# A change to a kernel

A Trainium2 kernel in Tile for eight cores. Each change is traced through the code before it is run; then its result is given, and at the end why.

## The inputs

From the reference program:

~~~python
D_MODEL = 1024
BATCH = 1
SEQ = 1024
DEPTH = 1
D_BRANCH = D_MODEL
N_BRANCH = 3
CONV_K = 31
HGRN_HEAD = 128
HGRN_HEADS = D_BRANCH // HGRN_HEAD
HGRN_CHUNK = 64
FOX_HEAD = 64
FOX_HEADS = D_BRANCH // FOX_HEAD
Q_BLOCK = 128
EPS = 1e-6
SPLIT_SIZES = (D_BRANCH, D_BRANCH, D_BRANCH,
               D_BRANCH, D_BRANCH, D_BRANCH, D_BRANCH,
               D_BRANCH, D_BRANCH, D_BRANCH, D_BRANCH, FOX_HEADS,
               N_BRANCH * D_MODEL)
N_IN = sum(SPLIT_SIZES)
kernel_name = 'hybrid_conv_hgrn2_fox_gated'
_drawn_inputs = setup_float32
def setup_float32(seed: int = 0) -> dict:
    key = jax.random.key(0)
    ks = jax.random.split(key, 15)
    nrm = jax.random.normal
    return {
        'x': nrm(ks[0], (BATCH, SEQ, D_MODEL), jnp.float32),
        'norm_g': 1.0 + 0.02 * nrm(ks[1], (DEPTH, D_MODEL), jnp.float32),
        'w_in': nrm(ks[2], (DEPTH, D_MODEL, N_IN), jnp.float32) * D_MODEL ** -0.5,
        'conv_w': nrm(ks[3], (DEPTH, CONV_K, D_BRANCH), jnp.float32) * CONV_K ** -0.5,
        'conv_b': 0.02 * nrm(ks[4], (DEPTH, D_BRANCH), jnp.float32),
        'conv_ln_g': 1.0 + 0.02 * nrm(ks[5], (DEPTH, D_BRANCH), jnp.float32),
        'conv_ln_b': 0.02 * nrm(ks[6], (DEPTH, D_BRANCH), jnp.float32),
        'hgrn_lb_logits': 0.5 * nrm(ks[7], (DEPTH, D_BRANCH), jnp.float32),
        'hgrn_norm_g': 1.0 + 0.02 * nrm(ks[8], (DEPTH, D_BRANCH), jnp.float32),
        'fox_f_bias': 2.0 + 0.1 * nrm(ks[9], (DEPTH, FOX_HEADS), jnp.float32),
        'fox_qn_g': 1.0 + 0.02 * nrm(ks[10], (DEPTH, FOX_HEAD), jnp.float32),
        'fox_kn_g': 1.0 + 0.02 * nrm(ks[11], (DEPTH, FOX_HEAD), jnp.float32),
        'w_branch': nrm(ks[12], (DEPTH, N_BRANCH, D_BRANCH, D_MODEL), jnp.float32) * D_BRANCH ** -0.5,
        'w_out': nrm(ks[13], (DEPTH, D_MODEL, D_MODEL), jnp.float32) * (0.5 * D_MODEL ** -0.5),
    }
def setup_float32(seed=0):
    import zlib
    import numpy as np
    out = dict(_drawn_inputs(seed))
    spreads = {}
    factors = {'norm_g': 8.0,
     'conv_b': 32.439,
     'conv_ln_g': 48.739,
     'conv_ln_b': 48.325,
     'hgrn_norm_g': 37.629,
     'fox_f_bias': 8.0,
     'fox_qn_g': 8.0,
     'fox_kn_g': 8.0}
    for name, (base, spread) in spreads.items():
        noise = np.random.default_rng([zlib.crc32(name.encode()), seed]).standard_normal(out[name].shape)
        drawn = base * np.exp(spread * noise) if base else spread * noise
        out[name] = __import__('jax').numpy.asarray(drawn.astype(out[name].dtype))
    for name, factor in factors.items():
        out[name] = (out[name] * factor).astype(out[name].dtype)
    return out
def setup_inputs():
    return {k: jnp.asarray(v).astype(jnp.bfloat16) for k, v in setup_float32(0).items()}
~~~

## The kernel

This version passes the check below.

~~~python
import concourse.bass as bass
from concourse import mybir
dt = mybir.dt
AF = mybir.ActivationFunctionType
ALU = mybir.AluOpType
AX = mybir.AxisListType
ET = mybir.EngineType
GROUP = [list(range(8))]
B16 = dt.bfloat16
F32 = dt.float32
ALL = ("core_a", "core_b", "hbm")
OFF = dict(a_val=0, a_glu=1024, a_gate=2048, b_q=3072, b_f=4096, b_i=5120, b_gate=6144,
           c_q=7168, c_k=8192, c_v=9216, c_gate=10240, c_f=11264, merge=11280)
def input_shard_spec():
    return {
        "x": (None, ALL, None),
        "conv_w": (None, None, ALL),
        "conv_b": (None, ALL),
        "conv_ln_g": (None, ALL),
        "conv_ln_b": (None, ALL),
        "hgrn_norm_g": (None, ALL),
        "fox_f_bias": (None, ALL),
    }
def kernel(tc, ins, outs):
    nc = tc.nc
    with tc.sbuf_pool(name="cst", bufs=1) as cst, \
            tc.sbuf_pool(name="wk", bufs=2) as wkp, tc.psum_pool(name="ps", bufs=1) as ps:
        pid = nc.sync.partition_id()
        with tc.manual_schedule(engines={ET.SP}):
            body(tc, nc, ins, outs, pid, cst, wkp, ps)
def body(tc, nc, ins, outs, pid, cst, wkp, ps):
    V, S, G, PE, SY = nc.vector, nc.scalar, nc.gpsimd, nc.tensor, nc.sync
    w_d = ins["w_in"][0]
    wk = w_d.rearrange("(k p) n -> p k n", p=128)
    out = outs[0]
    def mm():
        return ps.tile([128, 512], F32, name="mm", tag="mm", bufs=6)
    def tt():
        return ps.tile([128, 8, 128], B16, name="tt", tag="tt", bufs=2)
    TAGS = dict(yp="w_b_f", yct="w_b_q", ysq="w_c_q", zz="w_b_gate", ya="w_a_glu", A="w_a_val", yb="w_a_gate", yc="w_c_gate",
                KT="w_c_k", Sb="thg", yaT="uph", ybT="k1", ycT="q0", mixT="FP", mix="f", gth="W", junk="sga", h="sgb", E2="wtok")
    for n in ("wm0", "wm1", "wm2", "wb0", "wb1", "wb2", "wo", "full"):
        TAGS[n] = "big"
    def sb(shape, d, name):
        tag = TAGS.get(name, name)
        return cst.tile(shape, d, name=name, tag=tag, bufs=4 if tag == "big" else 1)
    def w4(name, shape=(128, 512)):
        return wkp.tile(list(shape), F32, name=name, tag="w4", bufs=4)
    def w2(name, shape=(128, 512)):
        return wkp.tile(list(shape), B16, name=name, tag="w2", bufs=5)
    xown = sb([128, 1024], B16, "xown")
    SY.dma_start(out=xown[:], in_=ins["x"][0])
    ones = sb([128, 128], B16, "ones")
    G.memset(ones[:], 1.0)
    idm = sb([128, 128], B16, "idm")
    G.affine_select(out=idm[:], in_=ones[:], pattern=[[-1, 128]], compare_op=ALU.is_equal, fill=0.0, base=0, channel_multiplier=1)
    vecs = sb([16, 128], B16, "vecs")
    V.memset(vecs[:], 0.0)
    S.dma_start(out=vecs[0:8], in_=ins["norm_g"].rearrange("a (k d) -> (a k) d", k=8))
    for r, n in enumerate(("conv_ln_g", "conv_ln_b", "hgrn_norm_g")):
        S.dma_start(out=vecs[8 + r:9 + r], in_=ins[n][:, :])
    for c in range(2):
        S.dma_start(out=vecs[11:12, 64 * c:64 * c + 64], in_=ins["fox_qn_g"][:, :])
        S.dma_start(out=vecs[12:13, 64 * c:64 * c + 64], in_=ins["fox_kn_g"][:, :])
    wts = {}
    def load_w(n):
        t = sb([128, 8, 128], B16, "w_" + n)
        SY.dma_start(out=t[:], in_=wk[:, :, bass.ds(pid * 128 + OFF[n], 128)])
        wts[n] = t
    for n in ("a_glu", "a_val", "b_f"):
        load_w(n)
    mhalf = sb([128, 8], F32, "mhalf")
    V.memset(mhalf[:], -0.5)
    epst = sb([128, 2], F32, "epst")
    V.memset(epst[:, 0:1], 1e-6)
    V.memset(epst[:, 1:2], 4e-6)
    ss = sb([128, 4], F32, "ss")
    junk = sb([128, 1024], B16, "junk")
    S.activation(junk[:], xown[:], AF.Square, scale=1.0 / 32, accum_out=ss[:, 0:1])
    V.tensor_scalar(out=ss[:, 1:2], in0=ss[:, 0:1], scalar1=1e-6, scalar2=None, op0=ALU.add)
    G.tensor_tensor(out=ss[:, 2:3], in0=ss[:, 1:2], in1=mhalf[:, 0:1], op=ALU.pow)
    h = sb([128, 1024], B16, "h")
    V.tensor_scalar(out=h[:], in0=xown[:], scalar1=ss[:, 2:3], scalar2=None, op0=ALU.mult)
    vT_ps = tt()
    PE.transpose(vT_ps[:, 0, 0:16], vecs[:], idm[0:16, 0:16])
    vT = sb([128, 16], F32, "vT")
    V.tensor_copy(vT[:], vT_ps[:, 0, 0:16])
    gT = vT[:, 0:8]
    hown = [sb([128, 4, 128], B16, "hown%d" % j) for j in range(2)]
    hT = [sb([128, 8, 4, 128], B16, "hT%d" % j) for j in range(2)]
    for j in range(2):
        p = tt()
        for k in range(4):
            PE.transpose(p[:, k], h[:, 512 * j + 128 * k:512 * j + 128 * k + 128], idm[:])
        V.tensor_tensor(out=hown[j][:], in0=p[:, 0:4], in1=gT[:, 4 * j:4 * j + 4].unsqueeze(2).to_broadcast([128, 4, 128]), op=ALU.mult)
    with tc.collective(replica_groups=GROUP, shared_outs=[hT[0][:], hT[1][:]], sems=2) as cc:
        incs = [cc.remote_dma_broadcast_einops(hT[j][:], hown[j][:], remote_sem=cc.sems[j], repeat="R p k t -> S p R k t") for j in range(2)]
        for j in range(2):
            cc.wait_inc(cc.sems[j], incs[j], acquire=[hT[j][:]])
    load_w("b_q")
    wtok = sb([128, 8, 258], B16, "wtok")
    SY.dma_start(out=wtok[:, :, 0:128], in_=wk[:, :, bass.ds(pid * 128 + OFF["b_i"], 128)])
    SY.dma_start(out=wtok[:, :, 128:256], in_=wk[:, :, bass.ds(pid * 128 + OFF["c_v"], 128)])
    SY.dma_start(out=wtok[:, :, 256:258], in_=wk[:, :, bass.ds(pid * 2 + OFF["c_f"], 2)])
    fb = sb([128, 2], B16, "fb")
    S.dma_start(out=fb[:], in_=ins["fox_f_bias"][:, :].to_broadcast([128, 2]))
    for n in ("c_q", "c_k"):
        load_w(n)
    cwd = sb([128, 4, 4, 32], B16, "cwd")
    V.memset(cwd[:], 0.0)
    cb4 = sb([128, 4], B16, "cb4")
    for q in range(4):
        S.dma_start(out=cwd[32 * q:32 * q + 31, :, q, :], in_=ins["conv_w"][0].rearrange("t (g c) -> t g c", g=4))
        S.dma_start(out=cb4[32 * q:32 * q + 32, :], in_=ins["conv_b"].rearrange("o (g c) -> (o c) g", g=4))
    for n in ("a_gate", "b_gate", "c_gate"):
        load_w(n)
    onef = sb([128, 128], F32, "onef")
    V.memset(onef[:], 1.0)
    trif = sb([128, 128], F32, "trif")
    G.affine_select(out=trif[:], in_=onef[:], pattern=[[1, 128]], compare_op=ALU.is_ge, fill=0.0, base=0, channel_multiplier=-1)
    negm = sb([128, 128], B16, "negm")
    zer = sb([128, 128], B16, "zer")
    V.memset(zer[:], 0.0)
    G.affine_select(out=negm[:], in_=zer[:], pattern=[[-1, 128]], compare_op=ALU.is_ge, fill=-1e30, base=0, channel_multiplier=1)
    b2 = sb([128, 2], B16, "b2")
    V.memset(b2[:], 0.0)
    V.memset(b2[0:64, 0:1], 1.0)
    V.memset(b2[64:128, 1:2], 1.0)
    i64 = sb([128, 64], dt.int16, "i64")
    G.memset(i64[:], 1)
    HS = [2, 4, 8, 16, 32, 64]
    masks = {}
    mE = sb([128, 64], dt.int16, "mE")
    G.affine_select(out=mE[:], in_=i64[:], pattern=[[-2, 64]], compare_op=ALU.is_equal, fill=0.0, base=0, channel_multiplier=1)
    mO = sb([128, 64], dt.int16, "mO")
    G.affine_select(out=mO[:], in_=i64[:], pattern=[[-2, 64]], compare_op=ALU.is_ge, fill=0.0, base=0, channel_multiplier=1)
    G.affine_select(out=mO[:], in_=mO[:], pattern=[[2, 64]], compare_op=ALU.is_ge, fill=0.0, base=1, channel_multiplier=-1)
    for H in HS:
        nb = 64 // H
        m = sb([128, 64], dt.int16, "msk%d" % H)
        mv = m[:].rearrange("p (n h) -> p n h", h=H)
        G.affine_select(out=mv, in_=i64[:].rearrange("p (n h) -> p n h", h=H), pattern=[[-2 * H, nb], [0, H]], compare_op=ALU.is_ge, fill=0.0, base=0, channel_multiplier=1)
        G.affine_select(out=mv, in_=mv, pattern=[[2 * H, nb], [0, H]], compare_op=ALU.is_ge, fill=0.0, base=H - 1, channel_multiplier=-1)
        masks[H] = m
    E = sb([128, 16, 128], B16, "E")
    G.tensor_tensor(out=E[:], in0=idm[:, 0:16].unsqueeze(2).to_broadcast([128, 16, 128]), in1=idm[:, 32:48].unsqueeze(2).to_broadcast([128, 16, 128]), op=ALU.add)
    hg = sb([128, 4], F32, "hg")
    V.tensor_scalar(out=hg[:, 0:2], in0=vT[:, 8:10], scalar1=0.5, scalar2=None, op0=ALU.mult)
    V.tensor_scalar(out=hg[:, 2:3], in0=vT[:, 10:11], scalar1=0.5, scalar2=None, op0=ALU.mult)
    gqk = sb([128, 1], F32, "gqk")
    V.tensor_tensor(out=gqk[:], in0=vT[:, 11:12], in1=vT[:, 12:13], op=ALU.mult)
    V.tensor_scalar(out=gqk[:], in0=gqk[:], scalar1=0.125, scalar2=None, op0=ALU.mult)
    def hrhs(k, hf):
        return hT[k // 4][:, 4 * hf:4 * hf + 4, k % 4, :]
    def proj(n, hf, ev):
        p = mm()
        for k in range(8):
            PE.matmul(p[:], lhsT=wts[n][:, k], rhs=hrhs(k, hf), start=k == 0, stop=k == 7)
        ev(p, slice(512 * hf, 512 * hf + 512), hf)
    uph = sb([128, 4, 256], B16, "uph")
    thg = sb([128, 1024], B16, "thg")
    U = sb([128, 4, 264], B16, "U")
    V.memset(U[:, :, 0:8], 0.0)
    def ev_glu(p, sl, hf):
        S.activation(thg[:, sl], p[:], AF.Tanh, scale=0.5)
    def ev_val(p, sl, hf):
        V.scalar_tensor_tensor(out=uph[:, :, 128 * hf:128 * hf + 128].rearrange("p q u -> p u q"), in0=thg[:, sl].rearrange("p (u q) -> p u q", q=4), scalar=1.0,
                               in1=p[:].rearrange("p (u q) -> p u q", q=4), op0=ALU.add, op1=ALU.mult)
    pgv = [(n, hf, mm()) for n in ("a_glu", "a_val") for hf in range(2)]
    for j in range(2):
        for n, hf, p in pgv:
            for k in range(4 * j, 4 * j + 4):
                PE.matmul(p[:], lhsT=wts[n][:, k], rhs=hrhs(k, hf), start=k == 0, stop=k == 7)
            if j == 1:
                (ev_glu if n == "a_glu" else ev_val)(p, slice(512 * hf, 512 * hf + 512), hf)
    for q in range(4):
        for g in range(4):
            SY.dma_start(out=U[32 * q:32 * q + 32, g, 8:264], in_=uph[32 * g:32 * g + 32, q, :])
    wm, wb = [], []
    def load_big(name, src):
        t = sb([128, 8, 1024], B16, name)
        for k in range(0, 8, 2):
            SY.dma_start(out=t[:, k:k + 2], in_=src[128 * k:128 * k + 256].rearrange("(k p) n -> p k n", p=128))
        return t
    for b in range(3):
        wm.append(load_big("wm%d" % b, w_d[:, OFF["merge"] + 1024 * b:OFF["merge"] + 1024 * b + 1024]))
    wb.append(load_big("wb0", ins["w_branch"][0, 0]))
    f = sb([128, 1024], F32, "f")
    k1 = sb([128, 1024], B16, "k1")
    q0 = sb([128, 1024], B16, "q0")
    Qs = sb([128, 1024], B16, "Qs")
    Ks = sb([128, 1024], B16, "Ks")
    def ev_f(p, sl, hf):
        th = w4("thf")
        S.activation(th[:], p[:], AF.Tanh, scale=0.5)
        V.tensor_scalar(out=f[:, sl], in0=th[:], scalar1=0.5, scalar2=0.5, op0=ALU.mult, op1=ALU.add)
        V.tensor_scalar(out=k1[:, sl], in0=th[:], scalar1=-0.5, scalar2=0.5, op0=ALU.mult, op1=ALU.add)
    def ev_silu2(dst):
        def fn(p, sl, hf):
            th = w2("ths")
            S.activation(th[:], p[:], AF.Tanh, scale=0.5)
            V.scalar_tensor_tensor(out=dst[:, sl], in0=th[:], scalar=1.0, in1=p[:], op0=ALU.add, op1=ALU.mult)
        return fn
    for hf in range(2):
        proj("b_f", hf, ev_f)
    for hf in range(2):
        proj("b_q", hf, ev_silu2(q0))
    sel = sb([128, 36], B16, "sel")
    for q in range(4):
        G.affine_select(out=sel[32 * q:32 * q + 32], in_=ones[32 * q:32 * q + 32, 0:36], pattern=[[1, 36]], compare_op=ALU.is_equal, fill=0.0, base=-30 - q, channel_multiplier=1)
    i32 = sb([128, 32], B16, "i32")
    for q in range(4):
        G.tensor_copy(i32[32 * q:32 * q + 32], idm[32 * q:32 * q + 32, 32 * q:32 * q + 32])
    W = sb([128, 144, 32], B16, "W")
    Tt = sb([128, 144], B16, "Tt")
    def conv_w():
        pT = mm()
        for g in range(4):
            PE.matmul(pT[:, 36 * g:36 * g + 36], lhsT=cwd[:, g].rearrange("p q c -> p (q c)"), rhs=sel[:], start=True, stop=True)
        V.tensor_copy(Tt[:], pT[:, 0:144])
        G.tensor_tensor(out=W[:], in0=Tt[:].unsqueeze(2).to_broadcast([128, 144, 32]), in1=i32[:].unsqueeze(1).to_broadcast([128, 144, 32]), op=ALU.mult)
    vb = sb([128, 8, 128], B16, "vb")
    vc = sb([128, 8, 128], B16, "vc")
    fl = sb([128, 8, 2], F32, "fl")
    def tokv(i):
        p = mm()
        for k in range(8):
            PE.matmul(p[:, 0:258], lhsT=hT[k // 4][:, i, k % 4, :], rhs=wtok[:, k], start=k == 0, stop=k == 7)
        S.activation(vb[:, i], p[:, 0:128], AF.Copy)
        S.activation(vc[:, i], p[:, 128:256], AF.Copy)
        V.tensor_tensor(out=fl[:, i], in0=p[:, 256:258], in1=fb[:], op=ALU.add)
    A = sb([128, 8, 128], B16, "A")
    G.memset(A[:], 0.0)
    q0v = q0[:].rearrange("p (c t two) -> p c t two", c=8, two=2)
    Av = A[:].rearrange("p c (t two) -> p c t two", two=2)
    ksv = Ks[:].rearrange("p (n two) -> p n two", two=2)
    k1v = k1[:].rearrange("p (n two) -> p n two", two=2)
    fv = f[:].rearrange("p (n two) -> p n two", two=2)
    LP = {}
    def lad_even():
        p = mm()
        for c in range(8):
            PE.matmul(p[:, 64 * c:64 * c + 64], lhsT=k1[:, 128 * c:128 * c + 128], rhs=q0v[:, c, :, 0], start=True, stop=True)
        G.tensor_tensor(out=ksv[:, :, 0], in0=k1v[:, :, 0], in1=fv[:, :, 1], op=ALU.mult)
        G.tensor_copy(ksv[:, :, 1], k1v[:, :, 1])
        V.tensor_tensor(out=Qs[:], in0=q0[:], in1=f[:], op=ALU.mult)
        V.copy_predicated(Av[:, :, :, 0], mE[:].unsqueeze(1).to_broadcast([128, 8, 64]), p[:].rearrange("p (c t) -> p c t", c=8))
    def up(H, PL, npl):
        pv2 = PL[:].rearrange("p (n two) -> p n two", two=2)
        n2 = npl // 2
        qv_ = Qs[:].rearrange("p (n two h) -> p n two h", two=2, h=H)
        kv_ = Ks[:].rearrange("p (n two h) -> p n two h", two=2, h=H)
        nPL = sb([128, n2], F32, "PL%d" % (2 * H))
        V.tensor_tensor(out=nPL[:], in0=pv2[:, :, 0], in1=pv2[:, :, 1], op=ALU.mult)
        if H >= 2:
            G.tensor_tensor(out=kv_[:, :, 0, :], in0=kv_[:, :, 0, :], in1=pv2[:, :, 1].unsqueeze(2).to_broadcast([128, n2, H]), op=ALU.mult)
        V.tensor_tensor(out=qv_[:, :, 1, :], in0=qv_[:, :, 1, :], in1=pv2[:, :, 0].unsqueeze(2).to_broadcast([128, n2, H]), op=ALU.mult)
        return nPL, n2
    def lad_odd():
        p = mm()
        for c in range(8):
            PE.matmul(p[:, 64 * c:64 * c + 64], lhsT=Ks[:, 128 * c:128 * c + 128], rhs=q0v[:, c, :, 1], start=True, stop=True)
        LP[2] = up(1, f, 1024)
        V.copy_predicated(Av[:, :, :, 1], mO[:].unsqueeze(1).to_broadcast([128, 8, 64]), p[:].rearrange("p (c t) -> p c t", c=8))
    def lad(H):
        qc = Qs[:].rearrange("p (c n two h) -> p c n two h", c=8, two=2, h=H)
        Ah = A[:].rearrange("p c (n two h) -> p c n two h", two=2, h=H)
        nbk = 64 // H
        p = mm()
        for c in range(8):
            PE.matmul(p[:, 64 * c:64 * c + 64].rearrange("p (n h) -> p n h", h=H), lhsT=Ks[:, 128 * c:128 * c + 128], rhs=qc[:, c, :, 1, :], start=True, stop=True)
        LP[2 * H] = up(H, *LP[H])
        pv = p[:].rearrange("p (c n h) -> p c n h", c=8, h=H)
        mk = masks[H][:].rearrange("p (n h) -> p n h", h=H)
        V.copy_predicated(Ah[:, :, :, 1, :], mk.unsqueeze(1).to_broadcast([128, 8, nbk, H]), pv)
    Qa = [sb([128, 1024], B16, "Qa%d" % hd) for hd in range(2)]
    Ka = [sb([128, 1024], B16, "Ka%d" % hd) for hd in range(2)]
    G.memset(Qa[0][64:128], 1.0)
    G.memset(Qa[1][0:64], 1.0)
    raws = {}
    stq = ps.tile([128, 512], F32, name="mm", tag="mm", bufs=6)
    def ev_qk(a):
        def fn(p, sl, hf):
            raw = wkp.tile([128, 512], F32, name="raw", tag="raw", bufs=4)
            S.activation(raw[:], p[:], AF.Copy)
            sq = w2("sqqk")
            G.tensor_tensor(out=sq[:], in0=raw[:], in1=raw[:], op=ALU.mult)
            raws[a, hf] = raw, sq
        return fn
    def qk_stats(a, hf):
        sq = raws[a, hf][1]
        for i4 in range(4):
            PE.matmul(stq[:, 0:32].rearrange("p (a h i) -> p a h i", a=2, h=2)[:, a, :, 4 * hf + i4], lhsT=sq[:, 128 * i4:128 * i4 + 128], rhs=b2[:], start=True, stop=True)
    la = sb([128, 16], F32, "la")
    lsn = sb([128, 8, 2], F32, "lsn")
    rqk = sb([128, 32], F32, "rqk")
    ST2 = sb([128, 128], B16, "ST2")
    V.memset(ST2[:], 0.0)
    STT2 = sb([128, 128], B16, "STT2")
    def small_logs():
        flf = fl[:].rearrange("p a b -> p (a b)")
        V.scalar_tensor_tensor(out=la[:], in0=flf, scalar=-1.0, in1=flf, op0=ALU.mult, op1=ALU.min)
        S.activation(la[:], la[:], AF.Exp)
        S.activation(la[:], la[:], AF.Ln, bias=1.0)
        S.activation(rqk[:], stq[:, 0:32], AF.Ln, scale=1.0 / 64, bias=epst[:, 0:1])
        S.activation(rqk[:], rqk[:], AF.Exp, scale=-0.5)
        V.tensor_copy(ST2[:, 0:32], rqk[:])
        V.tensor_tensor(out=ST2[:, 32:64], in0=rqk[:], in1=ST2[:, 0:32], op=ALU.subtract)
        V.tensor_scalar(out=lsn[:].rearrange("p a b -> p (a b)"), in0=flf, scalar1=0.0, scalar2=None, op0=ALU.min)
        V.tensor_tensor(out=lsn[:].rearrange("p a b -> p (a b)"), in0=la[:], in1=lsn[:].rearrange("p a b -> p (a b)"), op=ALU.subtract)
    E2l = []
    def mk_E2():
        E2 = sb([128, 2, 8, 128], B16, "E2")
        ida = idm[:, 0:32].rearrange("p (a h i) -> p a h i", a=2, h=2)
        idb = idm[:, 32:64].rearrange("p (a h i) -> p a h i", a=2, h=2)
        for a in range(2):
            for hd in range(2):
                G.tensor_tensor(out=E2[:, a, :, 64 * hd:64 * hd + 64], in0=ida[:, a, hd].unsqueeze(2).to_broadcast([128, 8, 64]),
                                in1=idb[:, a, hd].unsqueeze(2).to_broadcast([128, 8, 64]), op=ALU.add)
        E2l.append(E2)
    def qk_apply_t():
        pS = tt()
        PE.transpose(pS[:, 0], ST2[:], idm[:])
        V.tensor_copy(STT2[:], pS[:, 0])
    def qk_apply(a, hf):
        p = mm()
        for i4 in range(4):
            PE.matmul(p[:, 128 * i4:128 * i4 + 128], lhsT=E2l[0][:, a, 4 * hf + i4], rhs=STT2[:], start=True, stop=True)
        raw = raws[a, hf][0]
        sl = slice(512 * hf, 512 * hf + 512)
        for hd in range(2):
            ps_ = slice(64 * hd, 64 * hd + 64)
            if a == 0:
                V.scalar_tensor_tensor(out=Qa[hd][ps_, sl], in0=raw[ps_], scalar=gqk[ps_], in1=p[ps_], op0=ALU.mult, op1=ALU.mult)
            else:
                V.tensor_tensor(out=Ka[hd][ps_, sl], in0=raw[ps_], in1=p[ps_], op=ALU.mult)
    lex = sb([128, 8, 2], F32, "lex")
    nF = sb([128, 8, 2], F32, "nF")
    FP = sb([128, 8, 128], B16, "FP")
    G.memset(FP[:], 0.0)
    def fcum1():
        V.memset(lex[:, 0], 0.0)
        for i in range(1, 8):
            V.tensor_tensor(out=lex[:, i], in0=lex[:, i - 1], in1=lsn[:, i - 1], op=ALU.add)
        pF = mm()
        PE.matmul(pF[:, 0:16], lhsT=trif[:], rhs=lsn[:].rearrange("p a b -> p (a b)"), start=True, stop=False)
        PE.matmul(pF[:, 0:16], lhsT=onef[:], rhs=lex[:].rearrange("p a b -> p (a b)"), start=False, stop=True)
        V.tensor_copy(nF[:].rearrange("p a b -> p (a b)"), pF[:, 0:16])
        for part in range(3):
            for hd in range(2):
                col = part + (64 if hd == 0 else 0)
                V.tensor_copy(FP[:, :, col], nF[:, :, hd])
                if part < 2:
                    V.tensor_tensor(out=nF[:, :, hd], in0=nF[:, :, hd], in1=FP[:, :, col], op=ALU.subtract)
    def fcum2():
        for hf in range(2):
            p = mm()
            for i in range(4):
                PE.matmul(p[:, 128 * i:128 * i + 128], lhsT=FP[:, 4 * hf + i], rhs=idm[:], start=True, stop=True)
            sl = slice(512 * hf, 512 * hf + 512)
            S.activation(Ka[0][64:128, sl], p[64:128], AF.Copy)
            S.activation(Ka[1][0:64, sl], p[0:64], AF.Copy)
    sg = {n: sb([128, 1024], B16, "sg" + n) for n in "abc"}
    yp = sb([128, 4, 256], B16, "yp")
    yct = sb([128, 4, 256], B16, "yct")
    def conv(gg):
        p = mm()
        for g2 in range(2):
            g = 2 * gg + g2
            for m in range(9):
                PE.matmul(p[:, 256 * g2:256 * g2 + 256], lhsT=W[:, 36 * g + 4 * m:36 * g + 4 * m + 4, :].rearrange("p a c -> p (a c)"),
                          rhs=U[:, g, 8 - m:264 - m], start=m == 0, stop=m == 8)
        for g2 in range(2):
            g = 2 * gg + g2
            S.activation(yp[:, g], p[:, 256 * g2:256 * g2 + 256], AF.Identity, scale=0.5, bias=cb4[:, g:g + 1])
            for q in range(4):
                SY.dma_start(out=yct[32 * g:32 * g + 32, q, :], in_=yp[32 * q:32 * q + 32, g, :])
    yf = yct[:].rearrange("p q u -> p (q u)")
    ysq = sb([128, 1024], B16, "ysq")
    st = sb([128, 16], F32, "st")
    sta = sb([128, 8, 16], F32, "sta")
    STT = sb([128, 128], B16, "STT")
    ST = sb([128, 128], B16, "ST")
    V.memset(ST[:], 0.0)
    def conv_stats():
        S.activation(ysq[:], yf, AF.Square)
        pst = mm()
        for i in range(8):
            PE.matmul(pst[:, i:i + 1], lhsT=yf[:, 128 * i:128 * i + 128], rhs=ones[:, 0:1], start=True, stop=True)
            PE.matmul(pst[:, 8 + i:9 + i], lhsT=ysq[:, 128 * i:128 * i + 128], rhs=ones[:, 0:1], start=True, stop=True)
        V.tensor_copy(st[:], pst[:, 0:16])
        with tc.collective(replica_groups=GROUP, shared_outs=[sta[:]], sems=1) as cc:
            inc = cc.remote_dma_broadcast_einops(sta[:], st[:], remote_sem=cc.sems[0], repeat="R p f -> S p R f")
            cc.wait_inc(cc.sems[0], inc, acquire=[sta[:]])
    def conv_stats2():
        tot = sb([128, 16], F32, "tot")
        V.tensor_reduce(out=tot[:], in_=sta[:].rearrange("p r f -> p f r"), axis=AX.X, op=ALU.add)
        V.tensor_scalar(out=tot[:], in0=tot[:], scalar1=1.0 / 1024, scalar2=None, op0=ALU.mult)
        var = sb([128, 8], F32, "var")
        V.tensor_tensor(out=var[:], in0=tot[:, 0:8], in1=tot[:, 0:8], op=ALU.mult)
        V.tensor_tensor(out=var[:], in0=tot[:, 8:16], in1=var[:], op=ALU.subtract)
        V.tensor_scalar(out=var[:], in0=var[:], scalar1=0.0, scalar2=1e-6, op0=ALU.max, op1=ALU.add)
        rn = sb([128, 16], F32, "rn")
        G.tensor_tensor(out=rn[:, 0:8], in0=var[:], in1=mhalf[:], op=ALU.pow)
        V.scalar_tensor_tensor(out=rn[:, 8:16], in0=tot[:, 0:8], scalar=-1.0, in1=rn[:, 0:8], op0=ALU.mult, op1=ALU.mult)
        V.tensor_copy(ST[:, 0:16], rn[:])
        V.tensor_tensor(out=ST[:, 32:48], in0=rn[:], in1=ST[:, 0:16], op=ALU.subtract)
    def conv_t():
        pS = tt()
        PE.transpose(pS[:, 0], ST[:], idm[:])
        V.tensor_copy(STT[:], pS[:, 0])
    ya = sb([128, 1024], B16, "ya")
    zz = sb([128, 4, 256], B16, "zz")
    def conv_apply(hf):
        pr, pn = mm(), mm()
        for i in range(4):
            PE.matmul(pr[:, 128 * i:128 * i + 128], lhsT=E[:, 4 * hf + i], rhs=STT[:], start=True, stop=True)
            PE.matmul(pn[:, 128 * i:128 * i + 128], lhsT=E[:, 8 + 4 * hf + i], rhs=STT[:], start=True, stop=True)
        sl = slice(512 * hf, 512 * hf + 512)
        z1 = w4("z1")
        V.tensor_tensor(out=z1[:], in0=yf[:, sl], in1=pr[:], op=ALU.mult)
        z2 = w4("z2")
        V.tensor_tensor(out=z2[:], in0=z1[:], in1=pn[:], op=ALU.add)
        th = w2("thz")
        S.activation(th[:], z2[:], AF.Tanh, scale=hg[:, 0:1], bias=hg[:, 1:2])
        z3 = w2("z3")
        V.tensor_scalar(out=z3[:], in0=z2[:], scalar1=vT[:, 8:9], scalar2=vT[:, 9:10], op0=ALU.mult, op1=ALU.add)
        V.scalar_tensor_tensor(out=zz[:].rearrange("p q u -> p (q u)")[:, sl], in0=th[:], scalar=1.0, in1=z3[:], op0=ALU.add, op1=ALU.mult)
        if hf == 1:
            V.scalar_tensor_tensor(out=ya[:].rearrange("p (u q) -> p u q", q=4), in0=zz[:].rearrange("p q u -> p u q"), scalar=0.25,
                                   in1=sg["a"][:].rearrange("p (u q) -> p u q", q=4), op0=ALU.mult, op1=ALU.mult)
    def a2a(src, name):
        dst = sb([128, 8, 128], B16, name)
        with tc.collective(replica_groups=GROUP, shared_outs=[dst[:]], sems=1) as cc:
            inc = cc.remote_dma_broadcast_einops(dst[:], src[:].rearrange("p (s t) -> p s t", s=8), remote_sem=cc.sems[0], rearrange="R p S f -> S p R f")
            cc.wait_inc(cc.sems[0], inc, acquire=[dst[:]])
        return dst
    KT = sb([128, 8, 128], B16, "KT")
    Sb = sb([128, 8, 128], B16, "Sb")
    Sf = [sb([128, 128], F32, "Sf%d" % i) for i in range(2)]
    yb = sb([128, 1024], B16, "yb")
    def st_t():
        pK = tt()
        for c in range(8):
            PE.transpose(pK[:, c], Ks[:, 128 * c:128 * c + 128], idm[:])
        S.activation(KT[:], pK[:], AF.Copy)
    def st_kv(hf):
        PL = LP[128][0]
        p = mm()
        cs = [c for c in range(4 * hf, 4 * hf + 4) if c < 7]
        for c in cs:
            PE.matmul(p[:, 128 * (c % 4):128 * (c % 4) + 128], lhsT=KT[:, c], rhs=vb[:, c], start=True, stop=True)
        for c in cs:
            dst = Sf[c % 2]
            if c == 0:
                V.tensor_copy(dst[:], p[:, 0:128])
            else:
                V.scalar_tensor_tensor(out=dst[:], in0=Sf[(c + 1) % 2][:], scalar=PL[:, c:c + 1], in1=p[:, 128 * (c % 4):128 * (c % 4) + 128], op0=ALU.mult, op1=ALU.add)
            S.activation(Sb[:, c + 1], dst[:], AF.Copy)
    oss = sb([128, 24], F32, "oss")
    on = sb([128, 8, 128], B16, "on")
    def st_out(hf):
        po = mm()
        for c4 in range(4):
            c = 4 * hf + c4
            o = po[:, 128 * c4:128 * c4 + 128]
            PE.matmul(o, lhsT=A[:, c], rhs=vb[:, c], start=True, stop=c == 0)
            if c > 0:
                PE.matmul(o, lhsT=Qs[:, 128 * c:128 * c + 128], rhs=Sb[:, c], start=False, stop=True)
        jk = w2("osq")
        for c4 in range(4):
            S.activation(jk[:, 128 * c4:128 * c4 + 128], po[:, 128 * c4:128 * c4 + 128], AF.Square, accum_out=oss[:, 4 * hf + c4:4 * hf + c4 + 1])
        o4 = slice(4 * hf, 4 * hf + 4)
        V.tensor_scalar(out=oss[:, 8 + 4 * hf:12 + 4 * hf], in0=oss[:, o4], scalar1=1.0 / 128, scalar2=4e-6, op0=ALU.mult, op1=ALU.add)
        G.tensor_tensor(out=oss[:, 16 + 4 * hf:20 + 4 * hf], in0=oss[:, 8 + 4 * hf:12 + 4 * hf], in1=mhalf[:, 0:4], op=ALU.pow)
        V.tensor_tensor(out=on[:, o4], in0=po[:].rearrange("p (c v) -> p c v", c=4), in1=oss[:, 16 + 4 * hf:20 + 4 * hf].unsqueeze(2).to_broadcast([128, 4, 128]), op=ALU.mult)
    def st_fin():
        pT2 = tt()
        for c in range(8):
            PE.transpose(pT2[:, c], on[:, c], idm[:])
        V.scalar_tensor_tensor(out=yb[:].rearrange("p (c t) -> p c t", c=8), in0=pT2[:], scalar=hg[:, 2:3], in1=sg["b"][:].rearrange("p (c t) -> p c t", c=8), op0=ALU.mult, op1=ALU.mult)
    yc = sb([128, 1024], B16, "yc")
    nm = sb([128, 8, 2, 2], F32, "nm")
    den = sb([128, 8, 2, 2], F32, "den")
    Ps, PTs, pvs = {}, {}, {}
    def att_a(i, hd):
        L = 128 * (i + 1)
        pieces = [(0, min(L, 512))] + ([(512, L)] if L > 512 else [])
        sp = []
        qs = Qa[hd][:, 128 * i:128 * i + 128]
        for pi, (c0, c1) in enumerate(pieces):
            s = mm()
            last = c1 == L
            e = c1 - 128 if last else c1
            if e > c0:
                PE.matmul(s[:, 0:e - c0], lhsT=qs, rhs=Ka[hd][:, c0:e], start=True, stop=True)
            if last:
                PE.matmul(s[:, e - c0:c1 - c0], lhsT=qs, rhs=Ka[hd][:, e:c1], start=True, stop=False)
                PE.matmul(s[:, e - c0:c1 - c0], lhsT=idm[:], rhs=negm[:], start=False, stop=True)
            V.tensor_reduce(out=nm[:, i, hd, pi:pi + 1], in_=s[:, 0:c1 - c0], axis=AX.X, op=ALU.max, negate=True)
            sp.append(s)
        if len(pieces) == 2:
            V.tensor_tensor(out=nm[:, i, hd, 0:1], in0=nm[:, i, hd, 0:1], in1=nm[:, i, hd, 1:2], op=ALU.min)
        P = wkp.tile([128, 1024], B16, name="P", bufs=3)
        for pi, (c0, c1) in enumerate(pieces):
            S.activation(P[:, c0:c1], sp[pi][:, 0:c1 - c0], AF.Exp, bias=nm[:, i, hd, 0:1], accum_out=den[:, i, hd, pi:pi + 1])
        if len(pieces) == 2:
            V.tensor_tensor(out=den[:, i, hd, 0:1], in0=den[:, i, hd, 0:1], in1=den[:, i, hd, 1:2], op=ALU.add)
        V.reciprocal(den[:, i, hd, 0:1], den[:, i, hd, 0:1])
        Ps[i, hd] = P
    def att_b(i, hd):
        pt = tt()
        for j in range(i + 1):
            PE.transpose(pt[:, j], Ps[i, hd][:, 128 * j:128 * j + 128], idm[:])
        PT = wkp.tile([128, 8, 128], B16, name="PT", bufs=3)
        V.tensor_copy(PT[:, 0:i + 1], pt[:, 0:i + 1])
        PTs[i, hd] = PT
    yqs = {}
    def att_c(i, hd):
        pv = mm()
        for j in range(i + 1):
            PE.matmul(pv[:, 0:64], lhsT=PTs[i, hd][:, j], rhs=vc[:, j, 64 * hd:64 * hd + 64], start=j == 0, stop=j == i)
        if hd == 0:
            yqs[i] = wkp.tile([128, 128], B16, name="yq", bufs=3)
        V.tensor_scalar(out=yqs[i][:, 64 * hd:64 * hd + 64], in0=pv[:, 0:64], scalar1=den[:, i, hd, 0:1], scalar2=0.5, op0=ALU.mult, op1=ALU.mult)
    def att_d(i):
        pq = tt()
        PE.transpose(pq[:, 0], yqs[i][:], idm[:])
        V.tensor_tensor(out=yc[:, 128 * i:128 * i + 128], in0=pq[:, 0], in1=sg["c"][:, 128 * i:128 * i + 128], op=ALU.mult)
    gth = sb([128, 3, 8, 128], B16, "gth")
    mix = sb([128, 8, 128], F32, "mix")
    mixT = sb([128, 8, 128], B16, "mixT")
    yT = {}
    def merge(b, hf):
        p = mm()
        for i in range(4):
            ii = 4 * hf + i
            for k in range(8):
                PE.matmul(p[:, 128 * i:128 * i + 128], lhsT=wm[b][:, k, 128 * ii:128 * ii + 128], rhs=hown[k // 4][:, k % 4], start=k == 0, stop=k == 7)
        S.activation(gth[:, b, 4 * hf:4 * hf + 4].rearrange("p i t -> p (i t)"), p[:], AF.Tanh, scale=0.5)
    def branch(b, hf, first=False, last=False):
        p = mm()
        for i in range(4):
            ii = 4 * hf + i
            for c in range(8):
                PE.matmul(p[:, 128 * i:128 * i + 128], lhsT=wb[b][:, c, 128 * ii:128 * ii + 128], rhs=yT[b][:, c], start=c == 0, stop=c == 7)
        sl = slice(4 * hf, 4 * hf + 4)
        pv = p[:].rearrange("p (i t) -> p i t", i=4)
        if first:
            V.scalar_tensor_tensor(out=mix[:, sl], in0=gth[:, b, sl], scalar=1.0, in1=pv, op0=ALU.add, op1=ALU.mult)
        else:
            t = w4("tmix", (128, 4, 128))
            V.scalar_tensor_tensor(out=t[:], in0=gth[:, b, sl], scalar=1.0, in1=pv, op0=ALU.add, op1=ALU.mult)
            V.tensor_tensor(out=mixT[:, sl] if last else mix[:, sl], in0=mix[:, sl], in1=t[:], op=ALU.add)
    tokv(0)
    conv_w()
    lad_even()
    tokv(1)
    tokv(2)
    lad_odd()
    tokv(3)
    tokv(4)
    lad(2)
    tokv(5)
    tokv(6)
    lad(4)
    tokv(7)
    mk_E2()
    proj("c_q", 0, ev_qk(0))
    lad(8)
    proj("c_q", 1, ev_qk(0))
    qk_stats(0, 0)
    lad(16)
    proj("c_k", 0, ev_qk(1))
    qk_stats(0, 1)
    lad(32)
    proj("c_k", 1, ev_qk(1))
    qk_stats(1, 0)
    lad(64)
    conv(0)
    qk_stats(1, 1)
    small_logs()
    conv(1)
    st_t()
    fcum1()
    qk_apply_t()
    proj("a_gate", 0, ev_silu2(sg["a"]))
    st_kv(0)
    qk_apply(0, 0)
    qk_apply(0, 1)
    st_kv(1)
    proj("a_gate", 1, ev_silu2(sg["a"]))
    qk_apply(1, 0)
    qk_apply(1, 1)
    fcum2()
    conv_stats()
    proj("b_gate", 0, ev_silu2(sg["b"]))
    st_out(0)
    proj("b_gate", 1, ev_silu2(sg["b"]))
    conv_stats2()
    st_out(1)
    conv_t()
    units = [(i, hd) for i in range(7, -1, -1) for hd in range(2)]
    fillers = [
        lambda: proj("c_gate", 0, ev_silu2(sg["c"])),
        lambda: (conv_apply(0), proj("c_gate", 1, ev_silu2(sg["c"]))),
        lambda: (conv_apply(1), st_fin()),
        lambda: (yT.__setitem__(0, a2a(ya, "yaT")), merge(0, 0)),
        lambda: (yT.__setitem__(1, a2a(yb, "ybT")), merge(0, 1)),
        lambda: merge(1, 0), lambda: (wb.append(load_big("wb1", ins["w_branch"][0, 1])), merge(1, 1)),
        lambda: merge(2, 0), lambda: (merge(2, 1), wb.append(load_big("wb2", ins["w_branch"][0, 2]))),
        lambda: branch(0, 0, first=True), lambda: branch(0, 1, first=True),
        lambda: branch(1, 0),
    ]
    nu = len(units)
    for n in range(nu + 2):
        if n < nu:
            att_a(*units[n])
        if n >= 2:
            i, hd = units[n - 2]
            att_c(i, hd)
            if hd == 1:
                att_d(i)
        if fillers and n < nu:
            fillers.pop(0)()
        if 1 <= n <= nu:
            att_b(*units[n - 1])
    for fl_ in fillers:
        fl_()
    yT[2] = a2a(yc, "ycT")
    wo = load_big("wo", ins["w_out"][0])
    branch(1, 1)
    for hf in range(2):
        branch(2, hf, last=True)
    osb2 = [sb([128, 512], B16, "osb2%d" % hf) for hf in range(2)]
    full = sb([128, 2, 8, 512], B16, "full")
    for hf in range(2):
        p = mm()
        sl = slice(512 * hf, 512 * hf + 512)
        for i in range(8):
            PE.matmul(p[:], lhsT=mixT[:, i], rhs=wo[:, i, sl], start=i == 0, stop=i == 7)
        V.scalar_tensor_tensor(out=osb2[hf][:], in0=p[:], scalar=0.5, in1=xown[:, sl], op0=ALU.mult, op1=ALU.add)
    with tc.collective(replica_groups=GROUP, shared_outs=[full[:]], sems=2) as cc:
        incs = [cc.remote_dma_broadcast_einops(full[:, hf], osb2[hf][:], remote_sem=cc.sems[hf], repeat="R p f -> S p R f") for hf in range(2)]
        for hf in range(2):
            cc.wait_inc(cc.sems[hf], incs[hf], acquire=[full[:, hf]])
    for hf in range(2):
        SY.dma_start(out=out[0].rearrange("(r p) f -> p r f", p=128)[:, :, 512 * hf:512 * hf + 512], in_=full[:, hf])
~~~

## The check

Each version is built for the chip and then run in the instruction-level simulator with its race detector on. The run must end, and the outputs must be finite and agree with the reference within bounds. A version can fail by a data race, a semaphore race, a deadlock, NaN or inf, wrong values, a read of memory that it has not written, or a refusal by the build. The simulator fills memory that was never written with NaN and refuses most reads of bytes that still belong to an earlier tile. Tile gives a tile its slot at its first write; tiles of one tag take their slots in the order in which the code first writes them, while other ready work may be reordered; a deadlock over slots is found when the kernel is built.

## Change 1, to the kernel above

~~~diff
--- before.py
+++ after.py
@@ -38,8 +38,8 @@
     def tt():
         return ps.tile([128, 8, 128], B16, name="tt", tag="tt", bufs=2)
     TAGS = dict(yp="w_b_f", yct="w_b_q", ysq="w_c_q", zz="w_b_gate", ya="w_a_glu", A="w_a_val", yb="w_a_gate", yc="w_c_gate",
-                KT="w_c_k", Sb="thg", yaT="uph", ybT="k1", ycT="q0", mixT="FP", mix="f", gth="W", junk="sga", h="sgb", E2="wtok")
-    for n in ("wm0", "wm1", "wm2", "wb0", "wb1", "wb2", "wo", "full"):
+                KT="w_c_k", Sb="thg", yaT="uph", ybT="k1", ycT="q0", mixT="FP", mix="f", gth="W", wo0="hT0", wo1="hT1", junk="sga", h="sgb", E2="wtok")
+    for n in ("wm0", "wm1", "wm2", "wb0", "wb1", "wb2", "full"):
         TAGS[n] = "big"
     def sb(shape, d, name):
         tag = TAGS.get(name, name)
@@ -56,19 +56,22 @@
     G.affine_select(out=idm[:], in_=ones[:], pattern=[[-1, 128]], compare_op=ALU.is_equal, fill=0.0, base=0, channel_multiplier=1)
     vecs = sb([16, 128], B16, "vecs")
     V.memset(vecs[:], 0.0)
-    S.dma_start(out=vecs[0:8], in_=ins["norm_g"].rearrange("a (k d) -> (a k) d", k=8))
+    G.dma_start(out=vecs[0:8], in_=ins["norm_g"].rearrange("a (k d) -> (a k) d", k=8))
     for r, n in enumerate(("conv_ln_g", "conv_ln_b", "hgrn_norm_g")):
-        S.dma_start(out=vecs[8 + r:9 + r], in_=ins[n][:, :])
+        G.dma_start(out=vecs[8 + r:9 + r], in_=ins[n][:, :])
     for c in range(2):
-        S.dma_start(out=vecs[11:12, 64 * c:64 * c + 64], in_=ins["fox_qn_g"][:, :])
-        S.dma_start(out=vecs[12:13, 64 * c:64 * c + 64], in_=ins["fox_kn_g"][:, :])
+        G.dma_start(out=vecs[11:12, 64 * c:64 * c + 64], in_=ins["fox_qn_g"][:, :])
+        G.dma_start(out=vecs[12:13, 64 * c:64 * c + 64], in_=ins["fox_kn_g"][:, :])
     wts = {}
     def load_w(n):
         t = sb([128, 8, 128], B16, "w_" + n)
         SY.dma_start(out=t[:], in_=wk[:, :, bass.ds(pid * 128 + OFF[n], 128)])
         wts[n] = t
-    for n in ("a_glu", "a_val", "b_f"):
+    for n in ("a_glu", "a_val"):
         load_w(n)
+    wtok = sb([128, 8, 258], B16, "wtok")
+    SY.dma_start(out=wtok[:, :, 0:128], in_=wk[:, :, bass.ds(pid * 128 + OFF["b_i"], 128)])
+    SY.dma_start(out=wtok[:, :, 128:256], in_=wk[:, :, bass.ds(pid * 128 + OFF["c_v"], 128)])
     mhalf = sb([128, 8], F32, "mhalf")
     V.memset(mhalf[:], -0.5)
     epst = sb([128, 2], F32, "epst")
@@ -76,8 +79,9 @@
     V.memset(epst[:, 1:2], 4e-6)
     ss = sb([128, 4], F32, "ss")
     junk = sb([128, 1024], B16, "junk")
-    S.activation(junk[:], xown[:], AF.Square, scale=1.0 / 32, accum_out=ss[:, 0:1])
-    V.tensor_scalar(out=ss[:, 1:2], in0=ss[:, 0:1], scalar1=1e-6, scalar2=None, op0=ALU.add)
+    S.activation(junk[:, 0:640], xown[:, 0:640], AF.Square, scale=1.0 / 32, accum_out=ss[:, 0:1])
+    V.scalar_tensor_tensor(out=junk[:, 640:1024], in0=xown[:, 640:1024], scalar=1.0 / 1024, in1=xown[:, 640:1024], op0=ALU.mult, op1=ALU.mult, accum_out=ss[:, 3:4])
+    V.scalar_tensor_tensor(out=ss[:, 1:2], in0=ss[:, 0:1], scalar=1e-6, in1=ss[:, 3:4], op0=ALU.add, op1=ALU.add)
     G.tensor_tensor(out=ss[:, 2:3], in0=ss[:, 1:2], in1=mhalf[:, 0:1], op=ALU.pow)
     h = sb([128, 1024], B16, "h")
     V.tensor_scalar(out=h[:], in0=xown[:], scalar1=ss[:, 2:3], scalar2=None, op0=ALU.mult)
@@ -97,21 +101,18 @@
         incs = [cc.remote_dma_broadcast_einops(hT[j][:], hown[j][:], remote_sem=cc.sems[j], repeat="R p k t -> S p R k t") for j in range(2)]
         for j in range(2):
             cc.wait_inc(cc.sems[j], incs[j], acquire=[hT[j][:]])
-    load_w("b_q")
-    wtok = sb([128, 8, 258], B16, "wtok")
-    SY.dma_start(out=wtok[:, :, 0:128], in_=wk[:, :, bass.ds(pid * 128 + OFF["b_i"], 128)])
-    SY.dma_start(out=wtok[:, :, 128:256], in_=wk[:, :, bass.ds(pid * 128 + OFF["c_v"], 128)])
+    V.tensor_copy(wtok[:, 0, 256:257], hT[1][:, 7, 3, 0:1])
     SY.dma_start(out=wtok[:, :, 256:258], in_=wk[:, :, bass.ds(pid * 2 + OFF["c_f"], 2)])
+    for n in ("c_q", "c_k", "b_f", "b_q"):
+        load_w(n)
     fb = sb([128, 2], B16, "fb")
-    S.dma_start(out=fb[:], in_=ins["fox_f_bias"][:, :].to_broadcast([128, 2]))
-    for n in ("c_q", "c_k"):
-        load_w(n)
+    G.dma_start(out=fb[:], in_=ins["fox_f_bias"][:, :].to_broadcast([128, 2]))
     cwd = sb([128, 4, 4, 32], B16, "cwd")
     V.memset(cwd[:], 0.0)
     cb4 = sb([128, 4], B16, "cb4")
     for q in range(4):
-        S.dma_start(out=cwd[32 * q:32 * q + 31, :, q, :], in_=ins["conv_w"][0].rearrange("t (g c) -> t g c", g=4))
-        S.dma_start(out=cb4[32 * q:32 * q + 32, :], in_=ins["conv_b"].rearrange("o (g c) -> (o c) g", g=4))
+        G.dma_start(out=cwd[32 * q:32 * q + 31, :, q, :], in_=ins["conv_w"][0].rearrange("t (g c) -> t g c", g=4))
+        G.dma_start(out=cb4[32 * q:32 * q + 32, :], in_=ins["conv_b"].rearrange("o (g c) -> (o c) g", g=4))
     for n in ("a_gate", "b_gate", "c_gate"):
         load_w(n)
     onef = sb([128, 128], F32, "onef")
@@ -201,10 +202,6 @@
             S.activation(th[:], p[:], AF.Tanh, scale=0.5)
             V.scalar_tensor_tensor(out=dst[:, sl], in0=th[:], scalar=1.0, in1=p[:], op0=ALU.add, op1=ALU.mult)
         return fn
-    for hf in range(2):
-        proj("b_f", hf, ev_f)
-    for hf in range(2):
-        proj("b_q", hf, ev_silu2(q0))
     sel = sb([128, 36], B16, "sel")
     for q in range(4):
         G.affine_select(out=sel[32 * q:32 * q + 32], in_=ones[32 * q:32 * q + 32, 0:36], pattern=[[1, 36]], compare_op=ALU.is_equal, fill=0.0, base=-30 - q, channel_multiplier=1)
@@ -483,6 +480,7 @@
     nm = sb([128, 8, 2, 2], F32, "nm")
     den = sb([128, 8, 2, 2], F32, "den")
     Ps, PTs, pvs = {}, {}, {}
+    last_dve, last_pe = [None], [None]
     def att_a(i, hd):
         L = 128 * (i + 1)
         pieces = [(0, min(L, 512))] + ([(512, L)] if L > 512 else [])
@@ -506,14 +504,17 @@
             S.activation(P[:, c0:c1], sp[pi][:, 0:c1 - c0], AF.Exp, bias=nm[:, i, hd, 0:1], accum_out=den[:, i, hd, pi:pi + 1])
         if len(pieces) == 2:
             V.tensor_tensor(out=den[:, i, hd, 0:1], in0=den[:, i, hd, 0:1], in1=den[:, i, hd, 1:2], op=ALU.add)
-        V.reciprocal(den[:, i, hd, 0:1], den[:, i, hd, 0:1])
+        last_dve[0] = V.reciprocal(den[:, i, hd, 0:1], den[:, i, hd, 0:1])
         Ps[i, hd] = P
     def att_b(i, hd):
         pt = tt()
         for j in range(i + 1):
             PE.transpose(pt[:, j], Ps[i, hd][:, 128 * j:128 * j + 128], idm[:])
         PT = wkp.tile([128, 8, 128], B16, name="PT", bufs=3)
-        V.tensor_copy(PT[:, 0:i + 1], pt[:, 0:i + 1])
+        if hd == 0:
+            V.tensor_copy(PT[:, 0:i + 1], pt[:, 0:i + 1])
+        else:
+            S.activation(PT[:, 0:i + 1], pt[:, 0:i + 1], AF.Copy)
         PTs[i, hd] = PT
     yqs = {}
     def att_c(i, hd):
@@ -536,14 +537,14 @@
         for i in range(4):
             ii = 4 * hf + i
             for k in range(8):
-                PE.matmul(p[:, 128 * i:128 * i + 128], lhsT=wm[b][:, k, 128 * ii:128 * ii + 128], rhs=hown[k // 4][:, k % 4], start=k == 0, stop=k == 7)
+                last_pe[0] = PE.matmul(p[:, 128 * i:128 * i + 128], lhsT=wm[b][:, k, 128 * ii:128 * ii + 128], rhs=hown[k // 4][:, k % 4], start=k == 0, stop=k == 7)
         S.activation(gth[:, b, 4 * hf:4 * hf + 4].rearrange("p i t -> p (i t)"), p[:], AF.Tanh, scale=0.5)
     def branch(b, hf, first=False, last=False):
         p = mm()
         for i in range(4):
             ii = 4 * hf + i
             for c in range(8):
-                PE.matmul(p[:, 128 * i:128 * i + 128], lhsT=wb[b][:, c, 128 * ii:128 * ii + 128], rhs=yT[b][:, c], start=c == 0, stop=c == 7)
+                last_pe[0] = PE.matmul(p[:, 128 * i:128 * i + 128], lhsT=wb[b][:, c, 128 * ii:128 * ii + 128], rhs=yT[b][:, c], start=c == 0, stop=c == 7)
         sl = slice(4 * hf, 4 * hf + 4)
         pv = p[:].rearrange("p (i t) -> p i t", i=4)
         if first:
@@ -552,66 +553,56 @@
             t = w4("tmix", (128, 4, 128))
             V.scalar_tensor_tensor(out=t[:], in0=gth[:, b, sl], scalar=1.0, in1=pv, op0=ALU.add, op1=ALU.mult)
             V.tensor_tensor(out=mixT[:, sl] if last else mix[:, sl], in0=mix[:, sl], in1=t[:], op=ALU.add)
-    tokv(0)
-    conv_w()
-    lad_even()
-    tokv(1)
-    tokv(2)
-    lad_odd()
-    tokv(3)
-    tokv(4)
-    lad(2)
-    tokv(5)
-    tokv(6)
-    lad(4)
-    tokv(7)
     mk_E2()
-    proj("c_q", 0, ev_qk(0))
-    lad(8)
-    proj("c_q", 1, ev_qk(0))
-    qk_stats(0, 0)
-    lad(16)
-    proj("c_k", 0, ev_qk(1))
-    qk_stats(0, 1)
-    lad(32)
-    proj("c_k", 1, ev_qk(1))
-    qk_stats(1, 0)
-    lad(64)
-    conv(0)
-    qk_stats(1, 1)
+    for i in range(8):
+        tokv(i)
+        if i == 3:
+            conv_w()
+    for a in range(2):
+        for hf in range(2):
+            proj(("c_q", "c_k")[a], hf, ev_qk(a))
+            qk_stats(a, hf)
     small_logs()
-    conv(1)
-    st_t()
     fcum1()
     qk_apply_t()
-    proj("a_gate", 0, ev_silu2(sg["a"]))
-    st_kv(0)
-    qk_apply(0, 0)
-    qk_apply(0, 1)
-    st_kv(1)
-    proj("a_gate", 1, ev_silu2(sg["a"]))
-    qk_apply(1, 0)
-    qk_apply(1, 1)
     fcum2()
-    conv_stats()
-    proj("b_gate", 0, ev_silu2(sg["b"]))
-    st_out(0)
-    proj("b_gate", 1, ev_silu2(sg["b"]))
-    conv_stats2()
-    st_out(1)
-    conv_t()
+    for a in range(2):
+        for hf in range(2):
+            qk_apply(a, hf)
+    for hf in range(2):
+        proj("b_f", hf, ev_f)
+    for hf in range(2):
+        proj("b_q", hf, ev_silu2(q0))
+    conv(0)
+    conv(1)
+    def late(fn, ref):
+        def run():
+            with tc.issue_after(ref[0].ins):
+                fn()
+        return run
+    lads = [lad_even, lad_odd] + [lambda H=H: lad(H) for H in HS]
+    steps = {n: [] for n in range(18)}
+    for n, fn in enumerate(lads):
+        steps[n + 1].append(fn)
+    for j, n in enumerate("ccaabb"):
+        steps[j].append(lambda n=n, j=j: proj(n + "_gate", j % 2, ev_silu2(sg[n])))
+    steps[1].append(conv_stats)
+    steps[4].append(late(conv_stats2, last_dve))
+    steps[5] += [conv_t, lambda: conv_apply(0)]
+    steps[6] += [lambda: conv_apply(1), lambda: yT.__setitem__(0, a2a(ya, "yaT"))]
+    for j in range(6):
+        steps[6 + j].append(lambda j=j: merge(j // 2, j % 2))
+    steps[9].append(st_t)
+    steps[10].append(lambda: st_kv(0))
+    steps[11].append(lambda: st_kv(1))
+    steps[12].append(lambda: st_out(0))
+    steps[13].append(lambda: st_out(1))
+    steps[14] += [st_fin, lambda: yT.__setitem__(1, a2a(yb, "ybT"))]
+    steps[8].append(lambda: wb.append(load_big("wb1", ins["w_branch"][0, 1])))
+    steps[10].append(lambda: wb.append(load_big("wb2", ins["w_branch"][0, 2])))
+    steps[12].append(late(lambda: branch(0, 0, first=True), last_pe))
+    steps[13].append(lambda: branch(0, 1, first=True))
     units = [(i, hd) for i in range(7, -1, -1) for hd in range(2)]
-    fillers = [
-        lambda: proj("c_gate", 0, ev_silu2(sg["c"])),
-        lambda: (conv_apply(0), proj("c_gate", 1, ev_silu2(sg["c"]))),
-        lambda: (conv_apply(1), st_fin()),
-        lambda: (yT.__setitem__(0, a2a(ya, "yaT")), merge(0, 0)),
-        lambda: (yT.__setitem__(1, a2a(yb, "ybT")), merge(0, 1)),
-        lambda: merge(1, 0), lambda: (wb.append(load_big("wb1", ins["w_branch"][0, 1])), merge(1, 1)),
-        lambda: merge(2, 0), lambda: (merge(2, 1), wb.append(load_big("wb2", ins["w_branch"][0, 2]))),
-        lambda: branch(0, 0, first=True), lambda: branch(0, 1, first=True),
-        lambda: branch(1, 0),
-    ]
     nu = len(units)
     for n in range(nu + 2):
         if n < nu:
@@ -621,24 +612,27 @@
             att_c(i, hd)
             if hd == 1:
                 att_d(i)
-        if fillers and n < nu:
-            fillers.pop(0)()
         if 1 <= n <= nu:
             att_b(*units[n - 1])
-    for fl_ in fillers:
-        fl_()
+        for fn in steps[n]:
+            fn()
     yT[2] = a2a(yc, "ycT")
-    wo = load_big("wo", ins["w_out"][0])
+    wo = []
+    for j in range(2):
+        t = sb([128, 4, 1024], B16, "wo%d" % j)
+        SY.dma_start(out=t[:], in_=ins["w_out"][0, 512 * j:512 * j + 512].rearrange("(k p) n -> p k n", p=128))
+        wo.append(t)
+    late(lambda: branch(1, 0), last_pe)()
     branch(1, 1)
-    for hf in range(2):
-        branch(2, hf, last=True)
+    late(lambda: branch(2, 0, last=True), last_pe)()
+    branch(2, 1, last=True)
     osb2 = [sb([128, 512], B16, "osb2%d" % hf) for hf in range(2)]
     full = sb([128, 2, 8, 512], B16, "full")
     for hf in range(2):
         p = mm()
         sl = slice(512 * hf, 512 * hf + 512)
         for i in range(8):
-            PE.matmul(p[:], lhsT=mixT[:, i], rhs=wo[:, i, sl], start=i == 0, stop=i == 7)
+            PE.matmul(p[:], lhsT=mixT[:, i], rhs=wo[i // 4][:, i % 4, sl], start=i == 0, stop=i == 7)
         V.scalar_tensor_tensor(out=osb2[hf][:], in0=p[:], scalar=0.5, in1=xown[:, sl], op0=ALU.mult, op1=ALU.add)
     with tc.collective(replica_groups=GROUP, shared_outs=[full[:]], sems=2) as cc:
         incs = [cc.remote_dma_broadcast_einops(full[:, hf], osb2[hf][:], remote_sem=cc.sems[hf], repeat="R p f -> S p R f") for hf in range(2)]
~~~

### Trace

1. Hunks in order.
- `TAGS`: `wo0`→`hT0`, `wo1`→`hT1`; `wo` leaves tag `big` (4 slots).
- `vecs`, `fb`, `cwd`, `cb4` loads move from the S queue to the G queue.
- `wtok` parts 0:256 load before the h gather; `b_f` and `b_q` load later.
- The sum of squares splits 640/384 between S and V, using `ss[:, 3:4]` and `junk`.
- A V copy of one `hT[1]` column into `wtok` precedes the `c_f` load.
- `b_f`/`b_q` projections move after the q/k work.
- `last_dve`, `last_pe` are recorded; odd-head `PT` evacuation goes to S.
- The main sequence is rebuilt with `mk_E2()` first, then a `steps` table for 18 trips.
- `wo` becomes two [128,4,1024] tiles; `branch(1,0)` moves to the end.

2. DMA queue move. The destinations and sources keep shape and dtype, so nothing casts. The `vecs` rows follow `V.memset(vecs[:], 0.0)` and the `cwd` rows follow `V.memset(cwd[:], 0.0)`; these are tracked overlaps on tiles. The Trainium skill gives plain loads on the GpSimd queue as legal. Row 31 of each `cwd` quarter still comes from the memset, and `cb4` still gets all 128 partitions from four loads of 32. `PE.transpose(vT_ps..., vecs[:])` waits on those writers.

3. Square sum. S gives sum(x²)/1024 over 640 columns because its scale 1/32 is squared. V computes (x·1/1024)·x over 384, and 640+384=1024. The combine is (`ss0`+1e-6)+`ss3`, which equals the old value. `ss[:, 3:4]` is written by `accum_out=ss[:, 3:4]` before this read; columns 0 to 3 fit the [128,4] tile. Operands are SBUF, the accumulator is F32, and the two `junk` halves are disjoint. Does the V accumulator sum, rather than combine by `op1`? The lines defining that builder argument are left out, and the Trainium skill does not say which operation folds it here. This stays a residual risk.

4. The gate copy. `hT[1][:, 7, 3, 0:1]` is [128,1], inside [128,8,4,128], and the destination `wtok[:, 0, 256:257]` has the same shape. The following `SY.dma_start(out=wtok[:, :, 256:258], ...)` covers that column, so the write-after-write dependency makes SP wait for V, and V waits for the gather. The filler is overwritten before `tokv` reads 0:258: columns 0:128, 128:256 and 256:258 all have writers. Later SP loads wait behind it, and the gather does not need any of them.

5. `mk_E2()` before `tokv`. `E2="wtok"` has one slot, and E2's first write now stands ahead of eight readers of the old `wtok`. Could this be a slot cycle, or a read of overwritten bytes? The slot is given at E2's first write, and the release of `wtok` depends on all its accessors, the later `tokv` matmuls included. So the four G `tensor_tensor` writes are held until `tokv(7)` finishes on PE.

Does any `tokv` need something behind those G writes? `tokv(0)`: `hT`, `wtok`, one `mm` bank, then S copies and a V add with `fb`. The `fb` load on G is earlier in code than E2. `tokv(3)` is followed by `conv_w`, whose G product makes `W`; only `conv` reads `W`, and the `pT` bank is freed by V's copy to `Tt`. `tokv(7)` is the same as the first. E2 is first read in `qk_apply`, after all of these. Even if G stood still at E2, `tokv` completes, so the dependency graph has no loop.

6. q/k section. `stq` takes one of six `mm` banks at `qk_stats(0, 0)` and is freed by the Ln in `small_logs`; five remain. All 32 columns are covered by a=0,1 and hf=0,1. `raw` has 4 slots for 4 tiles, and `sqqk` uses at most 4 of 5 `w2` slots before PE reads them. `fl` is complete after `tokv(7)`, before `small_logs`. `fcum2` fills the bias rows of `Ka`, and `qk_apply` fills the others before the loop.

7. Moved projections and tag reuse. `b_f` and `b_q` finish in code before `conv(0)`, so `yp` (`w_b_f`) and `yct` (`w_b_q`) follow their last readers. `lad_even` at step 1 has `f`, `k1`, `q0`. `ysq` (`w_c_q`) is written at step 1, after both c_q projections. `zz` (`w_b_gate`) is first written in step 5, where the gate projection is listed ahead of `conv_t` and `conv_apply(0)`. `yc` (`w_c_gate`) starts in `att_d(7)` at n=3; the c gates ran at 0 and 1. `gth` (`W`) starts at step 6, after both convs.

8. Loop by hand. n=0: `att_a(7,0)`, then c_gate 0. n=1: `att_a(7,1)`, `att_b(7,0)`, `lad_even`, c_gate 1, `conv_stats`. n=3: `att_d(7)` reads `sg["c"]`, complete. n=6: `lad(16)`, `conv_apply(1)` with `sg["a"]` from steps 2 and 3, then the exchange and `merge(0,0)`. n=8: `lad(64)` makes `LP[128]`; n=9 `st_t`, 10 and 11 `st_kv`, 12 and 13 `st_out`, 14 `st_fin`. n=17: `att_c(0,1)`, `att_d(0)`, empty list. Every key 0 to 17 exists.

9. `big` slots. wm0, wm1, wm2, wb0 fill four. `wb1` loads at step 8, after `merge(0,*)` at 6 and 7 frees wm0. `wb2` at step 10 follows `merge(1,*)` at 8 and 9. `full` needs wm2, last read at step 11. SP's fixed order therefore meets only waits whose cause precedes it. `wb` is appended in order 0,1,2, matching the branch indices.

10. `issue_after`. At step 4 the reference is the reciprocal of unit 4; that attention unit needs no convolution result. At step 12 `last_pe` is the last matmul of `merge(2,1)`; at the end it is `branch(0,1)`, then `branch(1,1)`. All edges point forward, and none of the wrapped functions contains a collective. Whether the returned objects carry `.ins` is decided by lines left out.

11. S evacuation of `PT`: bf16 PSUM to bf16 SBUF with equal shapes. Reads of any dtype from PSUM are allowed to ScalarE by the Trainium skill. `att_c` reads only blocks 0 to i, which the copy wrote.

12. `wo`. 4·1024·2 = 8192 bytes equals `hT`'s 8·4·128·2. The last `hT` readers are the gate projections at step 5, and merges use `hown`. `wo[i // 4][:, i % 4, sl]` maps i=0, 5, 7 to rows 0, 640, 896: right. No new SBUF tag is added.

13. Weighing. No race, cycle or unwritten read follows from the traced lines. The riskiest access is E2's write over `wtok`, closed by the release depending on every `tokv` reader. The V accumulator's folding is the remaining doubt and would show as wrong values. The forecast is a pass.

Verdict before the run: it passes the check (chance of passing: 77 in 100).

### Result

The version passed the check.

## Why change 1 passed

A near version read memory that it had not written, or went out of bounds:

~~~text
concourse.bass_interp.WorkerFailure: Worker process crashed during simulation: 1 (exit code 1), 2 (exit code 1), 7 (exit code 1)
Worker 1 raised RuntimeError: Attempt to read data for sbuf tensor sgc_367 (id: 84) accessed memory that's uninitialized
(The other workers' errors are in this exception's `raised`, and on stderr.)
~~~

From that version to this one:

~~~diff
--- before.py
+++ after.py
@@ -585,5 +585,5 @@
     for n, fn in enumerate(lads):
         steps[n + 1].append(fn)
-    for j, n in enumerate("aabbcc"):
+    for j, n in enumerate("ccaabb"):
         steps[j].append(lambda n=n, j=j: proj(n + "_gate", j % 2, ev_silu2(sg[n])))
     steps[1].append(conv_stats)
~~~

One place easily broken is the gate order against the first transposed attention output.

`units` starts (7,0), (7,1), and trip n finishes `units[n - 2]`. At n=3 `att_d(7)` therefore reads `sg["c"][:, 128 * i:128 * i + 128]`, columns 896 to 1023. Within a trip, `att_d` runs before `for fn in steps[n]`.

With `"ccaabb"`, j=0 and j=1 put both halves of the c gate at steps 0 and 1. Columns 512 to 1023 are written at step 1, in code before the read at n=3. Rows a (steps 2, 3) still precede `conv_apply(1)` at 6, and b (steps 4, 5) precede `st_fin` at 14.

With `"aabbcc"` the c gate stands at steps 4 and 5, so `att_d(7)` at n=3 reads a tile nobody has written. The message names that tile: `sgc_367` is "uninitialized". It does not name the reading instruction, but only `att_d` reads that tile, and `att_d(7)` is its first reader in code.

The code shows the order and the message shows the unwritten tile: Tile orders a read after writes already traced and cannot supply a write that comes later. In the kernel before the change, the first two `fillers` held the c gate and protected the same read.

On a chip. No chip run of this version is shown, and a pass in the simulator leaves that open.

The trace in hindsight. Step 8 decided it: "`att_d(7)` reads `sg["c"]`, complete" is the ordering that the near version breaks, and step 7 places the c gates at 0 and 1. Step 13 called the E2 write the riskiest access, while the near run shows the gate order one string away from failing.



The pass settles, for the simulator, step 3's doubt about how `accum_out` folds and step 10's about `.ins`; both rested on left-out builder lines. It also bears out step 5's reading that E2 before `tokv` makes no slot cycle.

To carry over. When work is regrouped into a step table, list for each tile the trip of its first reader and the trip of the writer that covers those columns, including the order inside one trip.
